# A change to a kernel

A Trainium2 kernel in raw Bass. Each change is traced through the code before it is run; then its result is given, and at the end why.

## The inputs

From the reference program:

~~~python
D_MODEL = 2048
BATCH = 1
SEQ = 512
DEPTH = 1
DEC_BATCH = 8
DEC_SEQ = 8
PAST_LEN = 4096
PAGE_SIZE = 128
MIX_WIDTH = D_MODEL
GLA_WIDTH = MIX_WIDTH // 2
SSD_WIDTH = MIX_WIDTH - GLA_WIDTH
GLA_HEADS = 4
GLA_HEAD_V = GLA_WIDTH // GLA_HEADS
GLA_HEAD_K = GLA_HEAD_V // 2
GLA_KDIM = GLA_HEADS * GLA_HEAD_K
GLA_LOWRANK = 16
GLA_GATE_NORMALIZER = 16.0
SSD_HEADDIM = 64
SSD_HEADS = SSD_WIDTH // SSD_HEADDIM
SSD_STATE = 128
SSD_GROUPS = 2
SSD_HPG = SSD_HEADS // SSD_GROUPS
SSD_CONV = 4
SSD_CONV_CH = SSD_WIDTH + 2 * SSD_GROUPS * SSD_STATE
FFN_DIM = 5632
FFN_CONV = 3
CHUNK = 64
EPS = 1e-6
IN_SIZES = (GLA_KDIM, GLA_KDIM, GLA_WIDTH, GLA_WIDTH, GLA_LOWRANK,
            SSD_WIDTH, SSD_CONV_CH, SSD_HEADS)
IN_COLS = sum(IN_SIZES)
kernel_name = "hymba_gla_ssd_convffn_step"
~~~

The reference program's inputs, by name, type and shape:

~~~text
x_prompt: float32 [1, 512, 2048]
x_sample: float32 [8, 8, 2048]
state_gla: float32 [1, 8, 4, 128, 256]
state_ssd: float32 [1, 8, 16, 64, 128]
state_ssd_conv: float32 [1, 8, 3, 1536]
state_ffn_conv: float32 [1, 8, 2, 11264]
norm_mix_pre: float32 [1, 2048]
norm_mix_post: float32 [1, 2048]
norm_ffn_pre: float32 [1, 2048]
norm_ffn_post: float32 [1, 2048]
w_in: float32 [1, 2048, 5664]
gla_w_gate2: float32 [1, 16, 512]
gla_b_gate: float32 [1, 512]
gla_norm: float32 [1, 256]
ssd_conv_w: float32 [1, 4, 1536]
ssd_conv_b: float32 [1, 1536]
ssd_dt_bias: float32 [1, 16]
ssd_A_log: float32 [1, 16]
ssd_D: float32 [1, 16]
ssd_norm: float32 [1, 1024]
w_out: float32 [1, 2048, 2048]
ffn_w_in: float32 [1, 2048, 11264]
ffn_conv_w: float32 [1, 3, 11264]
ffn_conv_b: float32 [1, 11264]
ffn_w_out: float32 [1, 5632, 2048]
~~~

## The kernel

This version passes the check below. Parts that the changes do not touch are left out, as marked.

~~~python
from contextlib import ExitStack
import numpy as np
import concourse.bass as bass
from concourse import mybir
F32 = mybir.dt.float32
F32R = mybir.dt.float32r
U8 = mybir.dt.uint8
ALU = mybir.AluOpType
ACT = mybir.ActivationFunctionType
P = 128
D = 2048
SEQ, BATCHES, DEC = 512, 8, 8
SMP = BATCHES * DEC
T = SEQ + SMP
KT = D // P
GH, GK, GV = 4, 128, 256
RANK = 16
SH, SD, SN, SG = 16, 64, 128, 2
# ... lines 19 to 21 left out
FC = 3
EPS = 1e-6
GATE_NORM = 16.0
CH = 128
NC = SEQ // CH
HALF = T // 2
# ... lines 28 to 36 left out
KP = KT // 2
UP_UNITS = KP // 2
STD = 4
W_UNIT0 = FFN_UNIT0 + STD * UP_UNITS
# ... lines 41 to 48 stand in the diff
LAST_USE = [max(i for i, (p, kp) in enumerate(STEPS) if kp == k) for k in range(DOWN_KP)]
DOWN_UNITS = len(STEPS) // 2
ALL_UNITS = WUNITS + DOWN_UNITS
TAIL_UNIT0 = DOWN_UNIT0 + DOWN_UNITS
# ... lines 53 to 58 stand in the diff
(G21, G22, G11, G4, G3, G1, G2) = range(7)
(A11, A12, A22, S3, S1, S2, S4) = range(7)
PRODUCTS = ((A11, B11), (A12, B21), (S2, T2), (S3, T3), (S1, T1), (S4, B22), (A22, T4))
DOWN_PRODUCTS = ((A11, G11), (A12, G21), (S2, G2), (S3, G3), (S1, G1), (S4, G22), (A22, G4))
M_AT = (0, 2, 3, 1, 5, 6, 4)
M_SPLIT = 4
# ... lines 65 to 69 left out
BESIDE = 32
# ... lines 71 to 76 left out
for _name, _w in (("mix_pre", 16), ("mix_post", 16), ("ffn_pre", 16), ("ffn_post", 16), ("gate_b", 4),
# ... lines 78 to 93 left out
def build(nc, xT, weights, vecs, ident_d, masks_d, gate2, sconv_in, fconv_in, fvec_d, gla_in,
# ... lines 95 to 99 left out
    with ExitStack() as ctx:
# ... lines 101 to 104 left out
        m_stage = sb("m_stage", [P, 7 * HALF])
        w_sum_b = sb("w_sum_b", [P, 1024])
# ... lines 107 to 112 left out
        with nc.sbuf_tensor("x_flat", [P, 2 * KT, T], F32) as x_flat:
            pass
        with nc.sbuf_tensor("ops_a", [P, 2 * KT * T], F32R) as ops_a:
# ... lines 116 to 122 left out
        with nc.sbuf_tensor("smalls", [P, 2448], F32) as smalls:
            pass
        with nc.sbuf_tensor("ops_c", [P, 2448], F32R) as ops_c:
# ... lines 126 to 129 left out
        with nc.sbuf_tensor("misc", [P, T], F32) as misc:
# ... lines 131 to 135 left out
        with nc.sbuf_tensor("arena", [P, 16768], F32) as arena:
            pass
        with nc.sbuf_tensor("ops_b", [P, 16768], F32R) as ops_b:
# ... lines 139 to 144 left out
        with nc.sbuf_tensor("tail", [P, 4736], F32) as tail:
            pass
        with nc.sbuf_tensor("w_third", [P, 4736], F32R) as w_third:
# ... lines 148 to 151 left out
        work = ctx.enter_context(nc.psum_tensor("psum_work", [P, 4, 512], F32))
        def V(name, j=0, rows=P):
            return vec[0:rows, COL[name] + j:COL[name] + j + 1]
        def A(off, n, rows=P):
            return arena[0:rows, off:off + n]
# ... lines 157 to 169 left out
        S = TL(3712, 1024).rearrange("p (h v) -> p h v", h=GH)
# ... lines 171 to 213 left out
        XF = x_flat[:].rearrange("p n t -> p (n t)")
        def m_of(j, first=0, stop=7):
            return A(2016 * j + first * HALF, (stop - first) * HALF)
        def acc(d):
            return A(2016 * (d // 2) + 576 + 576 * (d % 2), 576)
        def acc_rows(first, n):
            return A(1008 * first + 576, 1152).rearrange("p (d t) -> p d t", d=2)[:, :, n * HALF:(n + 1) * HALF]
# ... lines 221 to 225 left out
        def h_pair(j):
            at = 1152 * (7, 2, 3, 4, 5, 6, 1, 0)[j]
            return A(at, 1152)
        def h_of(kt):
            at = 0 if kt % 2 else 576
# ... lines 231 to 244 left out
        def w_slot(w, low):
            s = (w + 2) % 3
            if s == 2:
                flat = w_third[:, 1024 + 1792 * low:1024 + 1792 * (low + 1)]
            else:
                at = (2304, 256)[s]
                flat = (w_lo if low else w_hi)[:].rearrange("p r k n -> p (r k n)")[:, at:at + 1792]
            return flat.rearrange("p (k n) -> p k n", n=P)
        w_sums = [b.rearrange("p (k n) -> p k n", n=P) for b in (TL(0, 1024), w_sum_b[:])]
        fpads = XF[:, 16128:16128 + 2 * FPADW].rearrange("p (j t) -> p j t", j=2)
        fpad = [fpads[:, j] for j in range(2)]
        ftap = [XF[:, 17316:17316 + FPADW], A(16128, FPADW)]
        fvec = XF[:, 17910:17910 + 4 * 2 * FT]
        gbuf = fpad[0][:, FC - 1:FC - 1 + T]
        fout = smalls[:, 0:36 * FT]
        fstate = smalls[:, 212:212 + 32 * FT]
        part0, part1 = smalls[:, 1632:1920], smalls[:, 1920:2208]
        def g_high_part(kp):
            at = 16128 if kp % G_SLOTS == 4 else 4032 * (kp % G_SLOTS)
            return ops_a[:, at:at + 2016]
        def g_low_part(kp):
            at = 4032 * (kp % G_SLOTS) + 2016
# ... lines 267 to 273 stand in the diff
        g_tails_in = XF[:, 4032:4032 + 2304].rearrange("p (n h t) -> p n h t", h=2, t=T)[:, :, 1]
        h_in = XF[:, 6336:6336 + KT * T].rearrange("p (n t) -> p n t", n=KT)
        H_FIRST = 10
        fsum, fsum_v = A(0, 576), A(2016, 576)
        fsq = [A(2016 * (2 + i), 576) for i in range(4)]
        const_in = sem("const_in")
        gate2_in = sem("gate2_in")
        x_in = [sem("x_in%d" % i) for i in range(3)]
        raw_in = [sem("raw_in0"), sem("raw_in1")]
        hi_ready, lo_ready = sem("hi_ready"), sem("lo_ready")
        units_done = sem("units_done")
        taken = sem("taken")
# ... lines 286 to 288 left out
        h_m, y_m, added_p, added_v = (sem(n) for n in ("h_m", "y_m", "added_p", "added_v"))
# ... lines 290 to 327 left out
        squared, h_squared, msum_mm, mroot = (sem(n) for n in ("squared", "h_squared", "msum_mm", "mroot"))
# ... lines 329 to 331 left out
        op_sum, op_high, op_low = (sem(n) for n in ("op_sum", "op_high", "op_low"))
        ws_ready, whs_ready, wl_ready = (sem(n) for n in ("ws_ready", "whs_ready", "wl_ready"))
        part_out, g_st = sem("part_out"), sem("g_st")
        h_back, y_st = sem("h_back"), sem("y_st")
        block_in.append(sem("block_in4"))
        m_acc = [sem("m_acc0"), sem("m_acc1")]
        block = ctx.enter_context(nc.Block())
        def gla_hi(kt, n=1):
            return gla_ops[:, 12 + kt:12 + kt + n] if kt < 4 else gla_ops[:, kt - 4:kt - 4 + n]
        def gla_lo(kt, n=1):
# ... lines 342 to 370 left out
        LAST_TAKEN0 = DOWN_TAKEN0 + 7 * len(BY_VE)
# ... lines 372 to 374 left out
        LAST_MM0 = DOWN_MM0 + sum(6 + (s % 2 == 0) for s in END_STEP)
        def kp_landed(slot, times):
            return block_in[slot], (48, 48, 48, 96, 0)[slot] + 16 * times
        def up_taken(g):
            return UP_TAKEN0 + 6 * (g - STD)
        def up_mm(g):
# ... lines 381 to 397 stand in the diff
        def last_bank(e):
            return pair_of_banks((0, 1, 3)[e // 2 % 3])[:, e % 2, 0:HALF]
        def half_bank(e):
# ... lines 401 to 403 left out
        def _(sp):
# ... lines 405 to 420 left out
            for i in range(4):
                a, z = 2 * i, 2 * i + 2
                sp.wait_ge(*((x_read, i + 1) if i < 3 else (units_done, OUT_UNIT0 - 2)))
# ... lines 424 to 428 left out
            def kp_load(kp):
# ... lines 430 to 433 left out
                else:
                    sp.wait_ge(units_done, W_UNIT0 + freed(kp) + 1)
                    sp.wait_ge(g_st, 16 * (2 * kp + 2))
                sp.dma_start(g_sums(kp)[:, 0:1152].rearrange("p (n t) -> p n t", n=2),
                             g_spill[2 * kp:2 * kp + 2].rearrange("n p t -> p n t")).then_inc(block_in[kp % G_SLOTS], 16)
            def h_load(first, stop):
                sp.dma_start(h_in[:, first:stop], h_spill[first:stop].rearrange("n p t -> p n t")).then_inc(h_back, 16)
            for w in range(2, ALL_UNITS + 2):
# ... lines 442 to 448 left out
                if w == TAIL_FREED + 3:
                    sp.wait_ge(units_done, W_UNIT0 + TAIL_FREED + 1)
                    sp.dma_start(g_tails_in, g_spill[2 * DOWN_KP:FT].rearrange("n p t -> p n t")).then_inc(block_in[1], 16)
                if w == H_FREED + 3:
                    sp.wait_ge(units_done, W_UNIT0 + H_FREED + 1)
                    h_load(0, H_FIRST)
            weights_in((TAIL_UNIT0 + 2) // 2, UNITS // 2)
            sp.wait_ge(units_done, DOWN_UNIT0 + LAST_USE[18] // 2 + 1)
            h_load(H_FIRST, KT)
        @block.gpsimd
        def _(pool):
            def weight_lo(unit, slot, r):
                pool.wait_ge(hi_ready, unit + 1)
                nc.gpsimd.tensor_tensor(w_lo[:, slot], raw[:, r], w_hi[:, slot].bitcast(F32),
                                        ALU.subtract).then_inc(lo_ready, 1)
# ... lines 464 to 473 left out
            for j in range(4):
                pool.wait_ge(yhi, j + 1)
                nc.gpsimd.tensor_tensor(XC[:, j], XC[:, j], yh[:, j], ALU.subtract).then_inc(ylo, 1)
# ... lines 477 to 481 left out
            def add_x(n, kt):
# ... lines 483 to 485 left out
                nc.gpsimd.tensor_tensor(h, h, cut(xres(kt), n), ALU.add).then_inc(added_p, 1)
# ... lines 487 to 502 left out
            for p in STAGED:
                j = PASSES[p][1]
                for half, (first, stop) in enumerate(((0, M_SPLIT), (M_SPLIT, 7))):
                    pool.wait_ge(*product_out(p, stop - 1))
                    pool.dma_start(m_of(j, first, stop), m_stage[:, first * HALF:stop * HALF], accum_op=ALU.add)\
                        .then_inc(m_acc[half], 16)
            def square_sum(n, kt):
                pool.wait_ge(squared, Y_SQUARES0 + KT * n + kt + 1)
                done = POOL_SUMS.index(kt)
                if n or done:
                    pool.wait_ge(ysq_sum, len(POOL_SUMS) * n + done)
                nc.gpsimd.tensor_tensor(cut(fsum, n), cut(fsum if done else fsq[0], n), cut(fsq[kt % 4], n),
# ... lines 515 to 522 stand in the diff
            adds = [kt for kt in range(KT) if kt not in VE_ADDS[0]]
            for kt, first, stop in ((1, 0, 0), (3, 0, 0), (4, 0, 1), (6, 1, 1), (7, 1, 2), (9, 2, 2), (10, 2, 3),
                                    (12, 3, len(adds))):
                square_sum(1, kt)
                for j in range(first, stop):
# ... lines 528 to 532 left out
        def _(act):
            def weight_hi(unit, half_unit, slot, r, wait=True):
                act.wait_ge(raw_in[r], 16 * half_unit + 16)
                if wait:
                    act.wait_ge(units_done, unit - 3)
# ... lines 538 to 543 left out
            def root(out, psum, scale, done):
                nc.scalar.activation(halves(out), psum, ACT.Sqrt, bias=V("eps"), scale=scale).then_inc(done, 1)
# ... lines 546 to 550 left out
            for kt in range(KT):
                x = xin[kt // 4][:, kt % 4 * T:(kt % 4 + 1) * T]
                act.wait_ge(x_in[min(kt // 4, 2)], 32 if kt >= 8 else 16)
                nc.scalar.activation(x_hi[:, kt], x, ACT.Copy, scale=V("mix_pre", kt)).then_inc(x_hi_w, 1)
                if kt >= 4:
                    act.wait_ge(sq_used, kt // 2 - 1)
                nc.scalar.activation(xsq[kt % 4], x, ACT.Square).then_inc(sq_ready, 1)
# ... lines 558 to 570 left out
            for n in range(XBC_TILES):
# ... lines 572 to 581 left out
                nc.scalar.activation(conv_t[n % 2][:, 0:CONVW], q[:, 0:CONVW], ACT.Identity,
                                     bias=V("conv_b", n), scale=V("conv_w", 4 * n)).then_inc(tap0, 1)
# ... lines 584 to 684 left out
            def gap(m):
# ... lines 686 to 710 left out
                if m == GAP_SMP + 6:
                    for i, (z, a, b) in enumerate(z_parts):
                        act.wait_ge(yz, i + 1)
                        nc.scalar.activation(z, XC[:, a:b, 0:SEQ], ACT.Square).then_inc(ysq_r, 1)
                if m == GAP_YNORM - 1:
                    act.wait_ge(yz, 5)
                    nc.scalar.activation(zS, XC[:, 0:8, SEQ:T], ACT.Square).then_inc(ysq_r, 1)
# ... lines 718 to 802 left out
            def squares(h):
                if h >= 1:
                    act.wait_ge(gss, h)
                nc.scalar.activation(GE[:, 0:2 * T].rearrange("p (n t) -> p n t", n=2), oT[:, 2 * h:2 * h + 2, :],
                                     ACT.Square).then_inc(gsq, 1)
# ... lines 808 to 838 left out
            for c in range(3):
                act.dma_start(A(9216 + 2304 * c, 2304), xT[c]).then_inc(block_in[c], 16)
# ... lines 841 to 845 left out
            for c in range(2):
                d0 = 8 * c + KT
                with act.Fori(0, 2 - c) as i:
                    two_hi(4 * i + OUT_UNIT0 + 4 + d0, 2 * i + OUT_UNIT0 // 2 + 2 + d0 // 2, 2)
                    for j in range(4):
                        act.wait_ge(taken, 4 * i + j + OUT_TILE0 + d0 + 3)
                        act.wait_ge(sq_free, 4 * i + j + 8 * c + 1)
                        nc.scalar.activation(sq[j % 2], mix_of(c, i, j).rearrange("p o t -> p (o t)"),
                                             ACT.Square).then_inc(squared, 1)
# ... lines 855 to 859 left out
            def hi_a(w):
# ... lines 861 to 864 left out
                else:
                    act.wait_ge(units_done, unit - 2 if w >= 3 else W_UNIT0 - 2 if w == 1 else W_UNIT0)
# ... lines 867 to 870 left out
            def mix_square(e):
# ... lines 872 to 874 left out
                nc.scalar.activation(cut(sq[e % 2], n), cut(mix(HALF_TILE0 + j), n), ACT.Square).then_inc(squared, 1)
            def mix_root(n):
# ... lines 877 to 880 left out
                nc.scalar.activation(rstd[0:w, 8 * n + 2:8 * n + 3], work[0:w, 2 + n, 450:451], ACT.Sqrt,
                                     bias=V("eps", rows=w), scale=1.0 / D).then_inc(mroot, 1)
            def h_high(n, kt):
                act.wait_ge(added_p, KT * n + kt + 1)
                h = cut(h_of(kt), n)
                nc.scalar.activation(cut(x_std(kt, 0), n), h, ACT.Copy, scale=V("ffn_pre", kt)).then_inc(op_high, 1)
                if kt >= 2:
                    act.wait_ge(hsq_mm, KT * n + kt - 1)
                nc.scalar.activation(cut(sq[kt % 2], n), h, ACT.Square).then_inc(h_squared, 1)
# ... lines 890 to 961 left out
                    .then_inc(f_silu, 1)
            def g_out(c):
                act.wait_ge(f_prod, c + 1)
# ... lines 965 to 970 stand in the diff
                for q in range(2):
                    nc.scalar.activation(g_tail(2 * DOWN_KP + q, 0), g_tails_in[:, q], ACT.Copy).then_inc(op_high, 1)
            def take_pass(p):
                r, j, first, stop = PASSES[p]
                for q in range(7):
                    act.wait_ge(*product_done(p, q))
                    if r == 0:
                        to = m_of(j, M_AT[q], M_AT[q] + 1)
# ... lines 979 to 986 stand in the diff
                act.wait_ge(raw_in[v % 2], 16 * (unit // 2) + 16)
                act.wait_ge(units_done, TAIL_UNIT0 - 2 if v < 2 else TAIL_UNIT0 - 1)
                nc.scalar.activation(w_hi[:, (2 + v) % 4], raw[:, v % 2], ACT.Copy).then_inc(hi_ready, 1)
# ... lines 990 to 1043 left out
            for w in range(3, ALL_UNITS):
# ... lines 1045 to 1047 left out
                step = 2 * (w - WUNITS)
# ... lines 1049 to 1054 left out
                if u == 3 and w < WUNITS:
                    p1_copy(g)
                if step in END_STEP and END_STEP.index(step) not in BY_VE:
                    take_pass(END_STEP.index(step))
# ... lines 1059 to 1064 left out
                if w == WUNITS + 1:
                    act.wait_ge(f_padout, FT)
                    act.dma_start(fconv_out.rearrange("p b c -> p (b c)"), fout).then_inc(fo_st, 16)
                if conv and u == 2:
# ... lines 1069 to 1076 stand in the diff
                    hi_tail(w - ALL_UNITS + 2)
            hi_tail(2)
            hi_tail(3)
            def root_of_tokens(n):
                act.wait_ge(ysq_mm, 2 * n + 1)
                nc.scalar.activation(rstd[:, 8 * n:8 * n + 2], work[:, n, 448:450], ACT.Sqrt, bias=V("eps"), scale=1.0 / D)
                w = TOK_TILES[2][1]
                nc.scalar.activation(rstd[0:w, 8 * n + 2:8 * n + 3], work[0:w, n, 450:451], ACT.Sqrt,
                                     bias=V("eps", rows=w), scale=1.0 / D).then_inc(mroot, 1)
            for n in range(2):
                for kt in range(KT):
                    act.wait_ge(taken, LAST_TAKEN0 + KT * n + kt + 1)
                    if kt - 4 in POOL_SUMS or kt == 4:
# ... lines 1090 to 1096 stand in the diff
            root_of_tokens(1)
            def rows_out(n, first, stop):
# ... lines 1099 to 1106 stand in the diff
            act.wait_ge(y_st, 16 * KT)
            act.wait_ge(fo_st, 16)
            act.wait_ge(sconv_st, 16)
            act.wait_ge(ssd_p_out, 16)
# ... lines 1111 to 1115 left out
        def _(pe):
            def products(slot, k, ring, split, first, last, hi, lo):
                banks = pair_of_banks(ring)
                cuts = ((0, 0, split), (1, split, T))
                for n, a, b in cuts:
                    for part in (0, 1):
                        nc.tensor.matmul(banks[:, n, 0:b - a], w_hi[:, slot, k], (hi, lo)[part][:, a:b],
                                         start=first and part == 0, stop=False)
# ... lines 1124 to 1126 left out
            def project(tile, unit, slot, ring, split=HALF, before=None, middle=None, behind=2, between=None):
                pe.wait_ge(taken, tile - behind + 3)
                for half in range(2):
                    pe.wait_ge(lo_ready, unit + half + 1)
                    if half and middle:
                        middle()
                    for k in range(8):
# ... lines 1134 to 1137 left out
                        if k == 7:
                            mm.then_inc(units_done, 1)
# ... lines 1140 to 1157 left out
            for kt in range(KT):
                pe.wait_ge(x_split, kt + 1)
                mm = kt_of(0, kt)
                if kt == 7:
                    mm.then_inc(units_done, 1)
                if kt >= 8:
                    if kt == KT - 1:
                        mm.then_inc(units_done, 1)
# ... lines 1166 to 1169 left out
            mm.then_inc(units_done, 1)
            for kt in range(8, KT):
                mm = kt_of(1, kt)
            mm.then_inc(units_done, 1)
# ... lines 1174 to 1234 left out
            def ssd_read(b):
# ... lines 1236 to 1239 left out
                for j in range(8):
                    at = j * SMP + b * DEC
# ... lines 1242 to 1274 left out
            def att_step(s):
# ... lines 1276 to 1282 left out
                for h in range(GH):
                    for c in range(NC):
                        at = h * T + c * CH
# ... lines 1286 to 1289 left out
                if s in SAMPLE_STEPS:
                    pe.wait_ge(att_out, att_base(s) + 1)
                    for h in range(GH):
                        at = h * T + SEQ
# ... lines 1294 to 1303 left out
            def keys_by_tokens(tiles):
# ... lines 1305 to 1309 left out
                for tt in tiles:
                    n = P if tt < 4 else SMP
                    for h in range(GH):
                        at = h * T + tt * P
                        mm = nc.tensor.transpose(work[0:n, tt % 4, h * GK:(h + 1) * GK], GE[:, at:at + n], ident[:])
                    mm.then_inc(kd_tr, 1)
            def gla_chunk(c):
# ... lines 1317 to 1323 left out
                for n in range(8):
# ... lines 1325 to 1328 left out
                    if c >= 1:
                        at = h * T + c * CH
# ... lines 1331 to 1345 left out
            def gla_read(b):
                pe.wait_ge(*s0_landed(b))
                for n in range(8):
                    h, vh = n // 2, n % 2
                    at = h * T + SEQ + b * DEC
# ... lines 1351 to 1434 left out
            for i in range(4):
                half, tile = i // 2, N_TILE0 + BESIDE - 2 + i % 2
# ... lines 1437 to 1445 left out
                mm.then_inc(units_done, 1)
                gap(2 * BESIDE - 5 + i)
            def half_tile(tile, unit, slot, ring, ops, first=False, between=None):
                pe.wait_ge(taken, tile + 1)
                pe.wait_ge(lo_ready, unit + 1)
                for k in range(8):
# ... lines 1452 to 1454 left out
                    if k == 7:
                        mm.then_inc(units_done, 1)
# ... lines 1457 to 1494 left out
            for e in range(2 * HALF_TILES):
# ... lines 1496 to 1507 left out
                mm.then_inc(units_done if n else tile_mm, 1)
            def h_arrives(n, kt):
# ... lines 1510 to 1512 left out
                pe.wait_ge(op_low, KT * n + kt + 1)
            def first_std():
                for n, a, b in ((0, 0, 256), (1, 256, T)):
                    for kt in range(KT):
# ... lines 1517 to 1525 left out
                        if n and kt % 8 == 7:
                            mm.then_inc(units_done, 2)
# ... lines 1528 to 1531 left out
            def up_std(g):
# ... lines 1533 to 1537 left out
                for step in steps:
                    for j in range(2):
                        if g == 1 and j and 0 in step:
                            pe.wait_ge(mroot, 3)
                        for i in step:
                            kt = order[i]
                            half, k = kt // 8, kt % 8
# ... lines 1545 to 1548 left out
                            if j and i % 8 == 7:
                                mm.then_inc(units_done, 2)
# ... lines 1551 to 1559 left out
            def up_unit(g, u):
# ... lines 1561 to 1564 left out
                for kk in range(2):
                    kp = 2 * (LAST_UNITS[u] if g == FT - 1 else u) + kk
                    first, last = u == 0 and kk == 0, u == UP_UNITS - 1 and kk == 1
                    if g == STD:
                        pe.wait_ge(op_low, X_OPS0 + kp + 1)
# ... lines 1570 to 1583 left out
                mm.then_inc(units_done, 1)
# ... lines 1585 to 1587 left out
            def down_step(s):
# ... lines 1589 to 1591 left out
                first, last = s == FIRST_STEP[p], s == END_STEP[p]
# ... lines 1593 to 1595 left out
                pe.wait_ge(op_low, G_OPS0 + kp + 1)
# ... lines 1597 to 1608 left out
                if kk:
                    mm.then_inc(units_done, 1)
# ... lines 1611 to 1615 left out
            def last_down():
                pe.wait_ge(op_low, G_OPS0 + DOWN_KP + 2)
# ... lines 1618 to 1638 left out
            def tokens_squared(n):
                pe.wait_ge(ysq_sum, len(POOL_SUMS) * (n + 1))
                pe.wait_ge(ysq_vsum, len(VE_SUMS) * (n + 1))
                pe.wait_ge(squared, Y_SQUARES0 + KT * (n + 1))
# ... lines 1643 to 1663 left out
        def _(ve):
# ... lines 1665 to 1670 left out
            tt_op, ts_op, stt = nc.vector.tensor_tensor, nc.vector.tensor_scalar, nc.vector.scalar_tensor_tensor
# ... lines 1672 to 1702 left out
            def dt_steps(part):
# ... lines 1704 to 1726 left out
                if part == 3:
# ... lines 1728 to 1740 left out
                    tt_op(cum2[32:32 + SH], cumT, cum_hi.bitcast(F32), ALU.subtract).then_inc(setup, 1)
# ... lines 1742 to 1744 left out
            for n in range(XBC_TILES):
                q, o, r = pad[n % 2], conv_t[n % 2][:, 0:CONVW], (n + 1) % 2
                ve.wait_ge(units_done, 2 * n + 4)
# ... lines 1748 to 1871 left out
            def operands(s):
# ... lines 1873 to 1879 left out
                tt_op(q_out, q_b, ref, ALU.subtract).then_inc(sub_ready, 1)
# ... lines 1881 to 1935 left out
            def gap(m):
# ... lines 1937 to 1985 left out
                if m in (GAP_YNORM, GAP_YNORM + 1):
# ... lines 1987 to 1990 left out
                    for j in range(4 * g, 4 * g + 4):
                        stt(XC[:, j], XC[:, j], V("ssd_norm", j), y_root[:, g], ALU.mult, ALU.mult).then_inc(ymix, 1)
                if m == GAP_YNORM + 2:
                    ve.wait_ge(gate_out, GH)
                    own(ts_op(GB, GE, 0.0, None, ALU.min))
                    for j in range(4, 8):
                        ve.wait_ge(yhi, j + 1)
                        tt_op(XC[:, j], XC[:, j], yh[:, j], ALU.subtract).then_inc(ymix, 1)
# ... lines 1999 to 2028 left out
            for n in range(BESIDE):
                if n == BESIDE - 2:
                    gap(2 * n)
                    ve.wait_ge(units_done, 2 * (N_TILE0 + n) + 3)
                else:
                    ve.wait_ge(units_done, 2 * (N_TILE0 + n) + 2)
# ... lines 2035 to 2076 left out
            for d in range(KT):
                ve.wait_ge(units_done, OUT_UNIT0 + d + 1)
# ... lines 2079 to 2083 left out
            def add_square(c, i, j):
                ve.wait_ge(squared, 4 * i + j + 8 * c + 1)
                ve.wait_ge(sq_free, 4 * i + j + 8 * c + 2)
                tt_op(sqsum, sqsum, sq[j % 2], ALU.add).then_inc(sq_free, 1)
            for c in range(2):
                with ve.Fori(0, 2 - c) as i:
                    for j in range(4):
                        ve.wait_ge(units_done, 4 * i + j + OUT_UNIT0 + KT + 8 * c + 1)
# ... lines 2092 to 2141 left out
            def take_half(e):
                n, j = divmod(e, HALF_TILES)
                if n:
                    ve.wait_ge(units_done, HALF_UNIT0 + j + 1)
# ... lines 2146 to 2149 left out
            def add_half(e):
                n = e // HALF_TILES
                ve.wait_ge(squared, HALF_SQUARES0 + e + 1)
                ve.wait_ge(sq_free, HALF_SQUARES0 + e + 2)
                tt_op(cut(sqsum, n), cut(sqsum, n), cut(sq[e % 2], n), ALU.add).then_inc(sq_free, 1)
# ... lines 2155 to 2159 left out
            def h_low(n, kt):
                ve.wait_ge(op_high, KT * n + kt + 1)
                stt(cut(x_std(kt, 1), n), cut(h_of(kt), n), V("ffn_pre", kt), cut(x_std(kt, 0), n).bitcast(F32),
                    ALU.mult, ALU.subtract).then_inc(op_low, 1)
# ... lines 2164 to 2216 left out
            def form(j):
                if 2 <= j < 5:
                    ve.wait_ge(tile_mm, FREE_MM0 + j)
                if j == 5:
                    ve.wait_ge(units_done, W_UNIT0)
                if j in (1, 6, 7):
                    ve.wait_ge(op_low, X_OPS0 + j)
# ... lines 2224 to 2234 left out
            def x_lows(j):
# ... lines 2236 to 2239 left out
                tt_op(x_ops(j, 1)[:, a:], x_sums(j)[:, a:], x_ops(j, 0)[:, a:].bitcast(F32), ALU.subtract)\
                    .then_inc(op_low, 1)
# ... lines 2242 to 2246 left out
            def take_std(g, j):
                pd, banks = fpad[j], pair_of_banks(((1, 0), (3, 2))[g % 2][j])
                ve.wait_ge(units_done, FFN_UNIT0 + UP_UNITS * (g + 1))
# ... lines 2250 to 2256 left out
            def evacuate(g):
                at, split, n = FC - 1, FC - 1 + HALF, 7 * (g - STD)
# ... lines 2259 to 2262 left out
                tt_op(fpad[0][:, at:split], bank(n + 1), part0, ALU.add).then_inc(taken, 1)
# ... lines 2264 to 2268 left out
                tt_op(part1, bank(n + 3), part0, ALU.subtract).then_inc(taken, 1)
# ... lines 2270 to 2278 left out
                ve.wait_ge(units_done, W_UNIT0 + UP_UNITS * (g - STD + 1))
                tt_op(fpad[1][:, at:split], bank(n + 6), part1, ALU.add).then_inc(taken, 1)
# ... lines 2281 to 2284 left out
            def tap_two(c, j):
                t, o = 4 * (2 * c + j), ftap[j][:, 0:FCONVW]
                settle()
                stt(o, fpad[j][:, 2:2 + FCONVW], fvec[:, t + 2:t + 3], o, ALU.mult, ALU.add).then_inc(f_taps, 1)
# ... lines 2289 to 2297 left out
            def g_views(kp):
                f = g_sums(kp)
                return [f[:, i * HALF:(i + 1) * HALF] for i in range(7)]
            def g_first(kp):
                f = g_sums(kp).rearrange("p (n t) -> p n t", n=7)
                ve.wait_ge(*kp_landed(kp % G_SLOTS, kp // G_SLOTS + 1))
                own(tt_op(f[:, G3:G1 + 1], f[:, G4:G4 + 1].broadcast_to([P, 2, HALF]), f[:, G22:G11 + 1], ALU.subtract))
                return steps[0]
            def g_second(kp, first_step):
                f = g_views(kp)
                ve.wait_ge(own_step, first_step)
                own(tt_op(f[G2], f[G1], f[G22], ALU.subtract))
                return steps[0]
            def g_third(kp, second_step):
# ... lines 2312 to 2321 stand in the diff
                    k = 2 * DOWN_KP + q
                    tt_op(g_tail(k, 1), g_tails_in[:, q], g_tail(k, 0).bitcast(F32), ALU.subtract).then_inc(op_low, 1)
            def take_pass(p):
                j = PASSES[p][1]
                for half in range(2):
                    ve.wait_ge(m_acc[half], accumulated(p))
                for q in range(7):
                    ve.wait_ge(*product_done(p, q))
# ... lines 2330 to 2336 stand in the diff
                else:
                    for half in range(2):
                        ve.wait_ge(m_acc[half], accumulated(p))
                own(tt_op(m[:, 2:4], m[:, 2:4], m[:, 0:1].broadcast_to([P, 2, HALF]), ALU.add))
                settle()
                own(tt_op(m[:, 0], m[:, 1], m[:, 3], ALU.subtract))
                settle()
                own(tt_op(m[:, 1], m[:, 3], m[:, 5], ALU.subtract))
                settle()
                tt_op(m[:, 3], m[:, 6], m[:, 1], ALU.add)
                own(tt_op(m[:, 4:6], m[:, 4:6], m[:, 0:1].broadcast_to([P, 2, HALF]), ALU.add))
            def tail_lows(v):
                ve.wait_ge(hi_ready, TAIL_UNIT0 + v + 1)
                tt_op(w_lo[:, (2 + v) % 4], raw[:, v % 2], w_hi[:, (2 + v) % 4].bitcast(F32), ALU.subtract)\
                    .then_inc(lo_ready, 1)
            def std_low(n):
# ... lines 2353 to 2355 left out
                tt_op(w_lo[:, slot], raw[:, n % 2], w_hi[:, slot].bitcast(F32), ALU.subtract).then_inc(lo_ready, 1)
# ... lines 2357 to 2417 left out
            for w in range(3, ALL_UNITS):
                g, u = STD + w // UP_UNITS, w % UP_UNITS
                conv, kp = STD < g <= FT, g_made_at.get(w)
                step = 2 * (w - WUNITS)
                if w + 1 < ALL_UNITS:
                    direct_lows(w + 1)
                if w + 2 < ALL_UNITS:
                    first_step = sums_first(w + 2)
                if step in END_STEP and END_STEP.index(step) in BY_VE:
# ... lines 2427 to 2432 stand in the diff
                    second_step = sums_second(w + 2, first_step)
                if kp is not None:
                    g_second_step = g_second(kp, g_first_step)
# ... lines 2436 to 2439 left out
                if kp is not None:
                    g_third(kp, g_second_step)
                if conv and u < 2:
                    tap_two(g - 1, u)
                if conv and u == 2:
# ... lines 2445 to 2474 stand in the diff
                if n or done:
                    ve.wait_ge(ysq_vsum, len(VE_SUMS) * n + done)
                tt_op(cut(fsum_v, n), cut(fsum_v if done else fsq[2], n), cut(fsq[kt % 4], n),
                      ALU.add).then_inc(ysq_vsum, 1)
# ... lines 2479 to 2488 stand in the diff
                    square_sum(n, kt)
                if e == KT + 3:
                    reciprocals(4, (0,))
# ... lines 2492 to 2499 left out
def _tiles(rows):
    return np.swapaxes(rows.reshape((-1, P) + rows.shape[1:]), 0, 1)
def _weights(w_in, w_out, f_in, f_out):
    cut = np.cumsum([0, GH * GK, GH * GK, GH * GV, GH * GV, RANK, SH * SD, SH * SD + 2 * SG * SN, SH])
    q, k, v, g, lr, z, xbc, dt = (np.arange(cut[i], cut[i + 1]) for i in range(8))
    cols = np.concatenate([dt, q[:16], lr, q[:80], xbc, z, q, k, g[:2 * P], v, g[2 * P:]])
    def by_tile(w):
        return w.reshape(2, 8, P, -1, P).transpose(3, 0, 2, 1, 4).reshape(-1, P, 8, P)
    std = f_in.reshape(2, 8, P, 2, FT, P)[:, :, :, :, :STD].transpose(4, 0, 3, 2, 1, 5).reshape(-1, P, 8, P)
    up = f_in.reshape(UP_UNITS, 2, 2, P, 2, FT, P)
    up = np.stack([up[:, :, o, :, ab] for o, ab in ((0, 1), (0, 0), (1, 0), (1, 1))])
    up = up.transpose(4, 1, 3, 0, 2, 5)[STD:]
    up = np.concatenate([up[:-1], up[-1:, LAST_UNITS]]).reshape(-1, P, 8, P)
# ... lines 2513 to 2519 stand in the diff
    mixer[-4:] = mixer[[-4, -2, -3, -1]]
    return np.concatenate([mixer, out, std, up, blocks, tail])
def _masks():
# ... lines 2523 to 2525 left out
def _ffn_channels(a):
    a = a.reshape((2, BLOCKS, 2, P) + a.shape[1:])
    return np.moveaxis(np.swapaxes(a, 0, 1).swapaxes(1, 2).reshape((BLOCKS, 4, P) + a.shape[4:]), 2, 0)
def _ffn_channels_back(a):
    a = np.moveaxis(a, 0, 2).reshape((BLOCKS, 2, 2, P) + a.shape[3:])
    return np.swapaxes(a, 1, 2).swapaxes(0, 1).reshape((2 * F,) + a.shape[4:])
def kernel(**inputs):
# ... lines 2533 to 2535 left out
    x = np.concatenate([a["x_prompt"].reshape(SEQ, D), a["x_sample"].reshape(SMP, D)])
# ... lines 2537 to 2571 left out
    for name, v in arrays:
        v = np.ascontiguousarray(v)
        fed[f"in_{name}_dram"] = v
        args.append(nc.dram_tensor(f"in_{name}_dram", v.shape, mybir.dt.from_np(v.dtype), kind="ExternalInput").ap())
    for name, shape in outs:
        args.append(nc.dram_tensor(f"out_{name}_dram", shape, F32, kind="ExternalOutput").ap())
# ... lines 2578 to 2592 left out
~~~

## The check

Each version is built for the chip and then run in the instruction-level simulator with its race detector on. The run must end, and the outputs must be finite and agree with the reference within bounds. A version can fail by a data race, a semaphore race, a deadlock, NaN or inf, wrong values, a read of memory that it has not written, or a refusal by the build. The simulator fills memory that was never written with NaN and refuses most reads of bytes that still belong to an earlier tile.

## Change 1, to the kernel above

~~~diff
--- before.py
+++ after.py
@@ -41,8 +41,10 @@
 WUNITS = (FT - STD) * UP_UNITS
 DOWN_UNIT0 = W_UNIT0 + WUNITS
 DOWN_KP, DOWN_PAIRS = FT // 2 - 1, KT // 2
-WINDOWS = ((2, 5, 5, 5, 4),) * 4 + ((3, 5, 5, 5, 3),) * 2 + ((4, 5, 5, 4, 3), (5, 5, 5, 3, 3))
-PASSES = [(r, j, sum(WINDOWS[j][:r]), sum(WINDOWS[j][:r + 1])) for r in range(5) for j in range(DOWN_PAIRS)]
+WINDOWS = ((2, 3, 4, 3, 5, 4), (2, 3, 5, 3, 4, 4), (2, 3, 4, 5, 4, 3), (2, 4, 4, 5, 3, 3), (3, 4, 4, 4, 3, 3),
+           (3, 3, 5, 4, 3, 3), (4, 4, 3, 5, 3, 2), (4, 4, 4, 4, 5))
+PASSES = [(r, j, sum(WINDOWS[j][:r]), sum(WINDOWS[j][:r + 1])) for r in range(6) for j in range(DOWN_PAIRS)
+          if r < len(WINDOWS[j])]
 STEPS = [(p, kp) for p, (r, j, first, stop) in enumerate(PASSES) for kp in range(first, stop)]
 FIRST_STEP = [sum(q < p for q, kp in STEPS) for p in range(len(PASSES))]
 END_STEP = [sum(q <= p for q, kp in STEPS) - 1 for p in range(len(PASSES))]
@@ -53,6 +55,8 @@
 TAIL_UNITS = 4
 UNITS = TAIL_UNIT0 + TAIL_UNITS
 G_SLOTS = 5
+LAST_PASS = [max(p for p, (r, i, first, stop) in enumerate(PASSES) if i == j) for j in range(DOWN_PAIRS)]
+LAST_TILES = (14, 15) + tuple(range(14))
 BY_VE = (len(PASSES) - 2, len(PASSES) - 1)
 STAGED = [p for p, (r, j, first, stop) in enumerate(PASSES) if r and p not in BY_VE]
 (B21, B22, B11, T3, T1, T2, T4), PARTS, DIRECT = range(7), 7, 3
@@ -267,7 +271,7 @@
             return ops_c[:, 0:2016] if kp % G_SLOTS == 4 else ops_a[:, at:at + 2016]
         def g_sums(kp):
             at = 4032 * (kp % G_SLOTS) + 2016
-            return smalls[:, 0:2016] if kp % G_SLOTS == 4 else XF[:, at:at + 2016]
+            return m_stage[:] if kp == 0 else smalls[:, 0:2016] if kp % G_SLOTS == 4 else XF[:, at:at + 2016]
         def g_tail(q, low):
             at = 4032 + 1152 * (q - 2 * DOWN_KP) + 576 * low
             return ops_a[:, at:at + 576]
@@ -381,17 +385,25 @@
             return UP_MM0 + 6 * (g - STD)
         X_OPS0, G_OPS0 = 2 * KT, 2 * KT + KP
         def freed(kp):
+            if kp == 0:
+                return WUNITS - 14
             if kp < 4:
                 return WUNITS - 4 + kp // 2
             if kp == 4:
                 return WUNITS + 2
             return WUNITS + LAST_USE[kp - G_SLOTS] // 2
-        g_made_at = {WUNITS - 2: 0, WUNITS - 1: 1, WUNITS + 2: 2, WUNITS + 5: 3, WUNITS + 7: 4}
+        made = [WUNITS - 8, WUNITS - 2, WUNITS + 3, WUNITS + 6, WUNITS + 9]
         for _kp in range(5, DOWN_KP):
-            g_made_at[max(freed(_kp) + 2, max(g_made_at) + 1)] = _kp
+            made.append(max(freed(_kp) + 2, made[-1] + 3))
+        g_made_at = {w: kp for kp, w in enumerate(made)}
+        g_high_at = {(w if kp else WUNITS - 4): kp for kp, w in enumerate(made)}
+        g_low_at = {WUNITS - 3: ((0, 0),), WUNITS - 2: ((0, 1),), WUNITS - 1: ((1, 0), (1, 1))}
+        g_low_at[made[2] + 1] = ((2, 0), (2, 1))
+        for _kp in range(3, DOWN_KP):
+            for _half in range(2):
+                g_low_at[made[_kp] + 1 + _half] = ((_kp, _half),)
         TAIL_FREED, H_FREED = (WUNITS + LAST_USE[kp] // 2 for kp in (16, 17))
-        combined_at = {WUNITS + END_STEP[p] // 2 + 2: j for p, (r, j, first, stop) in enumerate(PASSES)
-                       if r == 4 and p not in BY_VE}
+        combined_at = {WUNITS + END_STEP[p] // 2 + 3: j for j, p in enumerate(LAST_PASS) if p not in BY_VE}
         L = BATCHES - LATE_B
         def cut(ap, n):
             return ap[:, n * HALF:(n + 1) * HALF]
@@ -515,8 +527,8 @@
                                         ALU.add).then_inc(ysq_sum, 1)
             def add_h(n, kt):
                 pool.wait_ge(y_m, KT * n + kt + 1)
-                a = cut(acc(kt), n)
-                nc.gpsimd.tensor_tensor(a, a, cut(h_in[:, kt ^ 1], n), ALU.add).then_inc(added_p, 1)
+                a = cut(acc(LAST_TILES[kt]), n)
+                nc.gpsimd.tensor_tensor(a, a, cut(h_in[:, LAST_TILES[kt] ^ 1], n), ALU.add).then_inc(added_p, 1)
             for kt in POOL_SUMS:
                 square_sum(0, kt)
             pool.wait_ge(h_back, 32)
@@ -965,6 +977,8 @@
                 act.dma_start(g_spill[c], gbuf).then_inc(g_st, 16)
             def g_highs(kp):
                 act.wait_ge(op_sum, KP + kp + 1)
+                if kp == 0:
+                    act.wait_ge(units_done, DOWN_UNIT0 - 3)
                 nc.scalar.activation(g_high_part(kp), g_sums(kp), ACT.Copy).then_inc(op_high, 1)
             def g_tail_highs():
                 act.wait_ge(*kp_landed(1, 5))
@@ -979,8 +993,8 @@
                     else:
                         to = m_stage[:, M_AT[q] * HALF:(M_AT[q] + 1) * HALF]
                         before = STAGED.index(p)
-                        if before and q in (0, M_SPLIT):
-                            act.wait_ge(m_acc[q // M_SPLIT], 16 * before)
+                        if q in (0, M_SPLIT):
+                            act.wait_ge(*((m_acc[q // M_SPLIT], 16 * before) if before else (op_low, G_OPS0 + 1)))
                     nc.scalar.activation(to, bank(7 * p + q), ACT.Copy).then_inc(part_out, 1)
             def hi_tail(v):
                 unit = TAIL_UNIT0 + v
@@ -1069,8 +1083,8 @@
                     g_out(g - 1)
                 if step + 1 in END_STEP and END_STEP.index(step + 1) not in BY_VE:
                     take_pass(END_STEP.index(step + 1))
-                if w in g_made_at:
-                    g_highs(g_made_at[w])
+                if w in g_high_at:
+                    g_highs(g_high_at[w])
                 if w == TAIL_FREED + 3:
                     g_tail_highs()
                 if w >= ALL_UNITS - 2:
@@ -1090,7 +1104,7 @@
                         act.wait_ge(ysq_sum, len(POOL_SUMS) * n + POOL_SUMS.index(max(kt - 4, 1)) + 1)
                     elif kt > 4:
                         act.wait_ge(ysq_vsum, len(VE_SUMS) * n + VE_SUMS.index(max(kt - 4, 5)) + 1)
-                    nc.scalar.activation(cut(fsq[kt % 4], n), cut(acc(kt), n), ACT.Square).then_inc(squared, 1)
+                    nc.scalar.activation(cut(fsq[kt % 4], n), cut(acc(LAST_TILES[kt]), n), ACT.Square).then_inc(squared, 1)
                     if n and kt == 2:
                         act.wait_ge(fo_st, 16)
                         root_of_tokens(0)
@@ -1099,8 +1113,8 @@
                 by_ve = sum(kt < stop for kt in VE_ADDS[n])
                 act.wait_ge(added_v, len(VE_ADDS[0]) * n + by_ve)
                 act.wait_ge(added_p, 2 * KT + (KT - len(VE_ADDS[0])) * n + stop - by_ve)
-                i, a = divmod(first, 4)
-                act.dma_start(yT[i, :, a:a + 2, n * HALF:(n + 1) * HALF], acc_rows(first, n)).then_inc(y_st, 16)
+                i, a = divmod(LAST_TILES[first], 4)
+                act.dma_start(yT[i, :, a:a + 2, n * HALF:(n + 1) * HALF], acc_rows(LAST_TILES[first], n)).then_inc(y_st, 16)
             for n in range(2):
                 for first in range(0, KT, 2):
                     rows_out(n, first, first + 2)
@@ -2312,10 +2326,13 @@
                 f = g_views(kp)
                 ve.wait_ge(own_step, second_step)
                 tt_op(f[G4], f[G21], f[G2], ALU.add).then_inc(op_sum, 1)
-            def g_lows(kp):
+            def g_lows(kp, half):
                 ve.wait_ge(op_high, G_OPS0 + kp + 1)
                 ve.wait_ge(op_sum, KP + kp + 1)
-                tt_op(g_low_part(kp), g_sums(kp), g_high_part(kp).bitcast(F32), ALU.subtract).then_inc(op_low, 1)
+                a, z = ((0, 4 * HALF), (4 * HALF, 7 * HALF))[half]
+                low = tt_op(g_low_part(kp)[:, a:z], g_sums(kp)[:, a:z], g_high_part(kp)[:, a:z].bitcast(F32), ALU.subtract)
+                if half:
+                    low.then_inc(op_low, 1)
             def g_tail_lows():
                 for q in range(2):
                     ve.wait_ge(op_high, G_OPS0 + DOWN_KP + q + 1)
@@ -2330,7 +2347,7 @@
                     m = m_of(j, M_AT[q], M_AT[q] + 1)
                     tt_op(m, bank(7 * p + q), m, ALU.add).then_inc(taken, 1)
             def combine(j):
-                p = 4 * DOWN_PAIRS + j
+                p = LAST_PASS[j]
                 m = m_of(j).rearrange("p (n t) -> p n t", n=7)
                 if p in BY_VE:
                     ve.wait_ge(*product_out(p, 6))
@@ -2427,6 +2444,8 @@
                     take_pass(END_STEP.index(step))
                 if w + 1 < ALL_UNITS:
                     sum_lows(w + 1)
+                for low_kp, half in g_low_at.get(w, ()):
+                    g_lows(low_kp, half)
                 if kp is not None:
                     g_first_step = g_first(kp)
                 if w + 2 < ALL_UNITS:
@@ -2445,30 +2464,29 @@
                     gate_product(g - 1)
                 if u == 3 and w < WUNITS:
                     evacuate(g)
+                if step + 1 in END_STEP[:-1] and END_STEP.index(step + 1) in BY_VE:
+                    take_pass(END_STEP.index(step + 1))
                 if w in combined_at:
                     combine(combined_at[w])
-                if kp is not None:
-                    g_lows(kp)
                 if w == TAIL_FREED + 3:
                     g_tail_lows()
                 if w >= ALL_UNITS - 2:
                     tail_lows(w - ALL_UNITS + 2)
-            combine(6)
             take_pass(BY_VE[1])
             def take_last(e):
                 ve.wait_ge(tile_mm, LAST_MM0 + e + 1)
-                a = cut(acc(e % KT), e // KT)
+                a = cut(acc(LAST_TILES[e % KT]), e // KT)
                 tt_op(a, last_bank(e), a, ALU.add).then_inc(taken, 1)
             def y_of(n, kt):
                 if kt == 0:
                     ve.wait_ge(ysq_mm, 2 * n + 2)
                     ve.wait_ge(h_back, 32)
                     ve.wait_ge(squared, Y_SQUARES0 + KT * (n + 1))
-                a = cut(acc(kt), n)
-                stt(a, a, V("ffn_post", kt), work[:, n, 0:HALF], ALU.mult, ALU.mult).then_inc(y_m, 1)
+                a, d = cut(acc(LAST_TILES[kt]), n), LAST_TILES[kt]
+                stt(a, a, V("ffn_post", d), work[:, n, 0:HALF], ALU.mult, ALU.mult).then_inc(y_m, 1)
                 if kt in VE_ADDS[n]:
                     ve.wait_ge(y_m, KT * n + kt + 1)
-                    tt_op(a, a, cut(h_in[:, kt ^ 1], n), ALU.add).then_inc(added_v, 1)
+                    tt_op(a, a, cut(h_in[:, d ^ 1], n), ALU.add).then_inc(added_v, 1)
             def square_sum(n, kt):
                 ve.wait_ge(squared, Y_SQUARES0 + KT * n + kt + 1)
                 done = VE_SUMS.index(kt)
@@ -2479,10 +2497,10 @@
             settle()
             for e in range(2 * KT):
                 take_last(e)
-                if e in (1, 5):
-                    tail_lows(2 + e // 4)
-                if e == 3:
-                    combine(7)
+                if e in (1, 6):
+                    tail_lows(2 + e // 5)
+                if e in (3, 5, 8):
+                    combine((4, 5, 6)[e // 3 - (e == 3)])
                     settle()
                 n, kt = divmod(e - 1, KT)
                 if kt in VE_SUMS:
@@ -2513,7 +2531,7 @@
     down = f_out.reshape(FT, P, KT, P).transpose(2, 0, 1, 3)
     blocks = [[down[2 * PASSES[p][1] + n, 2 * kp + 1 - o] for o, n in ((0, 1), (0, 0), (1, 0), (1, 1))] for p, kp in STEPS]
     blocks = np.array(blocks).reshape(DOWN_UNITS, 2, 4, P, P).transpose(0, 3, 2, 1, 4).reshape(-1, P, 8, P)
-    tail = down[:, 2 * DOWN_KP:].reshape(-1, 8, P, P).transpose(0, 2, 1, 3)
+    tail = down[list(LAST_TILES), 2 * DOWN_KP:].reshape(-1, 8, P, P).transpose(0, 2, 1, 3)
     out = w_out.reshape(2, 8, P, KT, P).transpose(0, 3, 2, 1, 4)[::-1]
     out = np.concatenate([out[:, 8:], out[:, :8]], axis=1).reshape(-1, P, 8, P)
     mixer = by_tile(w_in[:, cols])
~~~

### Trace

**Step 1. The hunks.**
- Constants: `WINDOWS` becomes seven rows of six windows and one of five; `PASSES` allows six rounds. `LAST_PASS` and `LAST_TILES` are new.
- `g_sums(0)` moves to `m_stage`.
- `freed(0)` and `made` change, as do `g_made_at`, `g_high_at`, `g_low_at` and `combined_at`.
- Pool: `add_h` goes through `LAST_TILES`.
- ACT: `g_highs(0)` waits on `units_done`. `take_pass` gets a wait on `op_low`. Squares and row output are permuted.
- VE: `g_lows` is split in halves. `combine` uses `LAST_PASS`, `take_pass` may run on `step + 1`, and `take_last` and `y_of` are permuted.
- VE end: `combine(6)` before the last pass is gone. Combines 4, 5 and 6 run after e = 3, 5, 8.
- Host: the tail weights are permuted.

**Step 2. Do the windows cover all of K?** Row 0 is 2+3+4+3+5+4 = 21, row 6 is 4+4+3+5+3+2 = 21, row 7 is 4+4+4+4+5 = 21, and the others also give 21. That makes 168 steps, 84 units and 47 passes. `LAST_PASS` is (40, 41, 42, 43, 44, 45, 46, 39), and `BY_VE` is (45, 46), so j = 5 and 6. Pass 45 covers steps 163 to 165 and pass 46 covers 166 and 167. Step 165 is odd, which is what `step + 1 in END_STEP[:-1]` catches at w = WUNITS+82; 167 is excluded and taken after the loop. Every pass is taken once.

**Step 3. Is `m_stage` safe for kp 0?** It is 7*288 = 2016 columns of F32, as `g_views` needs. The SP load fills 1152 columns, and `g_first`, `g_second` and `g_third` form the rest. ACT copies the highs at WUNITS-4 and VE makes the lows at WUNITS-3 and -2. The first staged pass (8) waits on `(op_low, G_OPS0 + 1)`, incremented only after the second half, so staging cannot overwrite a live sum. Whether left-out lines use `m_stage` earlier cannot be seen.

**Step 4. Do high and low of kp 0 overwrite live x operands?** The old guard was the load's wait, DOWN_UNIT0-4+1 = DOWN_UNIT0-3. The new `act.wait_ge(units_done, DOWN_UNIT0 - 3)` has the same value. The VE low waits on `op_high` after it, so the region of the low is covered too.

**Step 5. Do operands arrive in time?** Last uses of kp 0 to 4 are steps 18, 19, 31, 39, 46. Hence `made` for kp 5 to 9 is +12, +15, +18, +21, +25, and it ends at +69 for kp 20. First uses: kp 2 at step 10 (unit 5) with lows at +4; kp 4 at step 24 (unit 12) with lows at +10 and +11; kp 20 at step 145 (unit 72) with lows at +70 and +71. The tight one is kp 3: step 17 is in unit 8, and its second low is at VE w = +8. It stands after `direct_lows(9)` and `sum_lows(9)`. ACT's `take_pass(6)` of that iteration waits for step 17. That is free of a cycle if ACT's highs for unit 9 stand before that take; those lines are left out.

**Step 6. Do the tail counts still hold?** kp 16 is last used at step 141, so `TAIL_FREED` is +70 and both tail casts are at +73, after kp 20's lows at +71. `op_low` counts stay in order. `H_FREED` is 150//2 = 75; ten tiles end at column 12096, inside slots 1 and 2. The remaining six wait for step 163's unit, which frees slot 3.

**Step 7. When is each combine done?** END_STEP of passes 40 to 43 is 149, 153, 156, 159, giving w = +77, +79, +81, +82; pass 39 ends at 145, giving +75. Pass 44 ends at 162, giving +84, which equals ALL_UNITS and lies outside the loop. The index `(4, 5, 6)[e // 3 - (e == 3)]` gives 4 at e=3, 5 at e=5, 6 at e=8. `take_last` reaches tile 8 (j=4) at e=10, tile 10 at e=12 and tile 12 at e=14. So each accumulator is combined before its own take.

**Step 8. Does anything else write those blocks before the late combines?** `m_of(j)` is A(2016*j, 2016). The square buffers are `fsq = [A(2016 * (2 + i), 576) for i in range(4)]`:
- fsq[0] at 4032, block 2
- fsq[1] at 6048, block 3
- fsq[2] at 8064, block 4
- fsq[3] at 10080, block 5

Each is the first 576 columns of its block, which are m[:, 0] and m[:, 1]. The old code combined only block 7 during the takes, outside all four. Blocks 4 and 5 are now combined there.

**Step 9. What orders ACT's squares against those combines?** ACT runs `act.wait_ge(taken, LAST_TAKEN0 + KT * n + kt + 1)` and then writes `cut(fsq[kt % 4], n)`. For n=0, kt=2 it needs `taken` at LAST_TAKEN0+3, which VE gives in `take_last(2)`. It then writes columns 8064 to 8351, exactly m[:, 0] of block 4. VE goes on to `take_last(3)` and then `combine(4)`, which reads `m[:, 0:1].broadcast_to(...)` twice and writes `own(tt_op(m[:, 0], m[:, 1], m[:, 3], ALU.subtract))`.

For kt=3, ACT needs LAST_TAKEN0+4 and writes 10080 to 10367, which is m[:, 0] of block 5. VE calls `combine(5)` only after `take_last(5)`.

Could a wait in `combine` hold ACT back? For j=4 it waits on `m_acc`, for j=5 on `product_out` or earlier steps; neither concerns `squared`, and none makes ACT wait for a combine. The extra ACT waits printed in that loop apply from kt=4 on. ACT and VE have separate streams ordered only by semaphores, as the Trainium skill's architecture overview says. So ACT's write and VE's accesses are unordered.

**Step 10. Remaining places.** `y_of`, `add_h`, `rows_out` and the tail weights all apply the same permutation. Pairs stay adjacent, since LAST_TILES[first] is even for every even `first`. The bank waits in `last_down` are left out.

**Step 11. Weighing.** The missing order between ACT's squares into fsq[2] and fsq[3] and `combine(4)` and `combine(5)` exists on every schedule. ACT would often overwrite product sums not yet combined, so values would be wrong as well, but the race detector should report the unordered access first. The kp 3 timing is a lesser doubt. The forecast is a data race in the arena.

Verdict before the run: it fails with a data race (chance of passing: 4 in 100).

### Result

The version failed with a data race.

~~~text
RaceCondition: Single-core race (core 0)
WRITE(arena) without proper synchronization with prior op WRITE(arena) that updates m_acc0 to 592, but this WRITE only waited on m_acc0 >= 576. The prior op is SDMA packets on SWDGE queue 0 (qPoolDynamic) engines 0,1,2,3,4,5,6,7,8,9,10,11,12,13,14,15 (#72 on engine 0).
Prior Instruction I-1261 :  PL DMACopy wait:S[part_out]>=352 out=[dt.float32@arena_set+8064:[[16768, 128], [1, 1152]]] in=[dt.float32@m_stage_set:[[2016, 128], [1, 1152]]] queue=qPoolDynamic mode=Copy oob_is_err=True cce_op=AluOpType.add single_packet=False ant_dge_precooked=False  update:S[m_acc0]+=16
Current Instruction I-5599 : ACT Activation wait:S[taken]>=348 out=[dt.float32@arena_set+8064:[[16768, 128], [1, 288]]] in=[dt.float32@arena_set+576:[[16768, 128], [1, 288]], 0, 1, 0] func=ActivationFunctionType.Square  update:S[squared]++1
~~~

## Trying a fix

Step 9 found this fault. `arena_set+8064` is `fsq[2]` and m[:, 0] of block 4; `taken` >= 348 is LAST_TAKEN0 + 3, before `combine(4)`. The DMA's 592 is 16 * 37, pass 44's accumulate, awaited only in that combine. Step 9's `fsq[3]` and block 5 need the same order.

~~~diff
--- before.py
+++ after.py
@@ -1100,5 +1100,5 @@
             for n in range(2):
                 for kt in range(KT):
-                    act.wait_ge(taken, LAST_TAKEN0 + KT * n + kt + 1)
+                    act.wait_ge(taken, LAST_TAKEN0 + {(0, 2): 5, (0, 3): 7}.get((n, kt), KT * n + kt + 1))
                     if kt - 4 in POOL_SUMS or kt == 4:
                         act.wait_ge(ysq_sum, len(POOL_SUMS) * n + POOL_SUMS.index(max(kt - 4, 1)) + 1)
~~~

`take_last(4)` and `take_last(6)` follow `combine(4)` and `combine(5)` with their `settle()`, so counts 5 and 7 order both first square writes after the combines and accumulates. A cycle is the new risk: VE's first square sum, likely kt = 5, comes at e = 6 after that take has raised `taken`, so ACT can proceed. Pool only waits longer. A left-out PE wait or a hidden wrong value remains possible, but the counts favour passing. Chance of passing: 85 in 100.

The patched version passed the check.

The pass confirms that the two later counts close the reported race and that no wait cycle arises in the simulator; the patched version was not run on a chip. It cures the fault and keeps the whole change. It gives up the overlap of ACT's squares kt 2 and 3 of n = 0 with `combine(4)` and `combine(5)`. That 592 is "awaited only in that combine" holds for printed lines; `accumulated` is left out. The run did not test the two counts apart.

## Why change 1 failed

The DMA page of the Trainium skill gives the rule: an accumulate reads its destination and writes it later, so wait for the earlier DMA's semaphore. A writer that reuses the block must be ordered after that DMA, here by that wait. Before the change, blocks 2 to 5 were combined inside the w loop, before any square. A chip could be harmed too: ACT's square can replace a product sum that `combine(4)` has yet to read (not run).

The trace in hindsight. The forecast was right, and steps 8 and 9 decided it. One sentence of step 9 is too broad: the printed ACT waits of that loop do not all start at kt = 4, since `act.wait_ge(fo_st, 16)` stands at kt = 2 for n = 1. It does not touch the n = 0 writes that the step judges. The message pairs ACT's write with an accumulating DMA rather than with the combine the trace named; both follow from block 4 still being live. Steps 3, 5 and 10 left doubts on omitted lines: earlier use of `m_stage`, the timing of kp 3, and the bank waits. The patched version keeps all that code and passes, so in the simulator these doubts are settled.

To carry over. When a change moves the last read or the last accumulate of a block later, list every scratch buffer that aliases the block, and check that its first writer is ordered after both, directly or through another engine's wait.
